# A change to a kernel

A Trainium2 kernel in raw Bass. Each change is traced through the code before it is run; then its result is given, and at the end why.

## The inputs

From the reference program:

~~~python
D_MODEL = 1024
BATCH = 1
SEQ = 256
DEPTH = 2
CHUNK = 64
EPS = 1e-6
ROPE_BASE = 10000.0
RET_HEADS = 4
RET_DIM = 128
RET_VDIM = 128
ATT_HEADS = 8
ATT_DIM = 64
ATT_LEFT_CHUNKS = 8
REL_CLIP = 128
REL_SIZE = CHUNK - 1 + REL_CLIP + 1
SB_HEADS = 16
SB_DIM = 64
SB_BLOCK = 128
N_EXPERTS = 16
N_GROUPS = 4
TOP_K = 2
D_EXPERT = 512
N_EVEN = (DEPTH + 1) // 2
N_ODD = DEPTH // 2
RET_W = RET_HEADS * RET_DIM
RET_VW = RET_HEADS * RET_VDIM
ATT_W = ATT_HEADS * ATT_DIM
EVEN_IN = 2 * RET_W + 2 * RET_VW + 3 * ATT_W
EVEN_MIX = RET_VW + ATT_W
EVEN_SPLITS = (RET_W, 2 * RET_W, 2 * RET_W + RET_VW, 2 * RET_W + 2 * RET_VW,
               2 * RET_W + 2 * RET_VW + ATT_W, 2 * RET_W + 2 * RET_VW + 2 * ATT_W)
SB_W = SB_HEADS * SB_DIM
ODD_IN = 3 * SB_W
HEAD_DIM = 64
N_A_LAYERS = DEPTH // 2
N_B_LAYERS = DEPTH - N_A_LAYERS
MEM_LEN = 256
MEM_HEADS = 4
MEM_W = MEM_HEADS * HEAD_DIM
RWKV_HEADS = (D_MODEL - MEM_W) // HEAD_DIM
RWKV_W = RWKV_HEADS * HEAD_DIM
BLOCK = 128
def setup_inputs(seed=0):
    out = dict(first_inputs(seed))
    for name, value in second_inputs(seed + 1).items():
        if name != "x":
            out[name + "_2"] = value
    return out
def setup_inputs(seed=0):
    import zlib
    import numpy as np
    out = dict(_drawn_inputs(seed))
    spreads = {}
    factors = {'att_q_norm_g': 8.0,
     'att_k_norm_g': 3.64,
     'ffn_pre_norm_2': 4.765,
     'mix_norm_2': 3.517,
     'ffn_post_norm_2': 5.769,
     'mem_norm_2': 8.0,
     'mem_q_norm_2': 8.0,
     'mem_k_norm_2': 8.0,
     'a_w_up_2': 5.368,
     'a_a0_2': 3.176,
     'a_kk_scale_2': 64.0,
     'a_k_a_2': 6.016,
     'a_lnx_g_2': 52.633,
     'a_lnx_b_2': 64.0,
     'b_q_norm_2': 8.0,
     'kv_norm_2': 22.355,
     'kv_k_norm_2': 21.697,
     'rel_bias_2': 17.36}
    for name, (base, spread) in spreads.items():
        noise = np.random.default_rng([zlib.crc32(name.encode()), seed]).standard_normal(out[name].shape)
        drawn = base * np.exp(spread * noise) if base else spread * noise
        out[name] = __import__('jax').numpy.asarray(drawn.astype(out[name].dtype))
    for name, factor in factors.items():
        out[name] = (out[name] * factor).astype(out[name].dtype)
    return out
~~~

## The kernel

This version passes the check below. Parts that the changes do not touch are left out, as marked.

~~~python
from contextlib import ExitStack
import math
import numpy as np
import concourse.bass as bass
from concourse import mybir
F32 = mybir.dt.float32
F32R = mybir.dt.float32r
BF16 = mybir.dt.bfloat16
U32 = mybir.dt.uint32
I32 = mybir.dt.int32
ALU = mybir.AluOpType
ACT = mybir.ActivationFunctionType
AX = mybir.AxisListType
P = 128
T = 256
NT = T // P
# ... lines 17 to 23 left out
CHUNK = 64
# ... lines 25 to 222 left out
SHIFTED = ["n_even", "n_moe0", "n_odd", "n_moe1"]
# ... lines 224 to 229 left out
HT, XN, PROJ, ROWS, WORK = 0, 2048, 4096, 11264, 15360
# ... lines 231 to 236 left out
NORM_OF = {"n_moe0": "even_out", "n_odd": "moe0", "n_moe1": "odd_out", "n_pre0": "moe1", "n_mix0": "pre0",
           "n_post0": "a_out", "n_kv": "post0", "n_mix1": "pre1", "n_post1": "b_out"}
STREAMED = list(NORM_OF)
def squares(nm):
    if nm not in STREAMED:
        return [(t, 0, D, 0, None) for t in range(NT)]
    src = NORM_OF[nm]
# ... lines 244 to 259 left out
def build(nc, a, out):
    ctx = ExitStack()
    with ctx:
        def sb(name, shape, dt=F32):
            return ctx.enter_context(nc.sbuf_tensor(name, shape, dt))
        sems = {}
        def sem(name):
            if name not in sems:
                sems[name] = ctx.enter_context(nc.semaphore(name))
            return sems[name]
        scratch_bias = nc.dram_tensor("bias_rows", [20, 512], F32, kind="Internal").ap()
# ... lines 271 to 292 left out
        psum = ctx.enter_context(nc.psum_tensor("psum", [P, 8, 512], F32))
        def bank(b, n=1):
            return psum[:, b, :] if n == 1 else psum[:, b:b + n, :].rearrange("p b n -> p (b n)")
        def view(off, *dims):
            n = int(np.prod(dims))
            v = pool[:, off:off + n]
            if len(dims) == 2:
                return v.rearrange("p (a b) -> p a b", a=dims[0])
            if len(dims) == 3:
                return v.rearrange("p (a b c) -> p a b c", a=dims[0], b=dims[1])
            return v
        off = 0
        K = {}
# ... lines 306 to 308 left out
        ident = K["ident"]
# ... lines 310 to 410 left out
        slots_a, slots_b = view(HT, KD, T), view(PROJ + ADA_W, KD, P)
# ... lines 412 to 425 left out
        q_mem_a = view(PROJ + 5120, NT, 256)
        F = view(PROJ, SHIFT_TILES, T)
        sh_tmp = [view(PROJ + 5632 + 260 * i, 260) for i in range(4)]
        W = [view(WORK + 1536 * i, 6, T) for i in range(6)]
        Wf = [view(WORK + 1536 * i, 1536) for i in range(6)]
        Fr, Fk, Fv = F[:, 0:6, :], F[:, 6:12, :], F[:, 12:18, :]
        rw_reset = view(XN + D, T)
        rk_cols = view(HT + 1536, 6, 2)
        ka_rest = view(HT + 1548, 6)
        q_mem_t = view(PROJ + 5632, 2, T)
        mem_p = [view(XN, 2, T), view(XN + 1280, 2, T)]
        mem_pt = [view(PROJ + 6144 + 512 * i, 512) for i in range(2)]
        e_up, e_down = view(ROWS, 1536), view(ROWS + 1536, 6, T)
        key_norm = W[5][0:12, 0, :]
        head_spread = view(ROWS, 768)[0:12]
        v_tok, b_tok, k_tok = (view(WORK + 1536 * i, NT, 768) for i in range(3))
        TT = pool[:, ROWS:ROWS + 1536].rearrange("p (i m n) -> p i m n", i=6, m=4)
# ... lines 443 to 452 stand in the diff
        out_m = [
            pool[:, WORK + 4608 + 512 * r:WORK + 5120 + 512 * r].rearrange("p (e w t n) -> p e w t n", e=2, w=2, t=NT)
            for r in range(2)]
        state = pool[:, WORK + 7680:WORK + 8832].rearrange("p (c i n) -> p c i n", c=3, i=6)
        y_r = xn[:, :, 0:768]
        yc = view(WORK + 4608, NT, 768)
        y_add = rwkv_par[:, 0:1536].rearrange("p (t n) -> p t n", t=NT)
        kd_t = view(PROJ, 6, T)
        v_d = view(PROJ + 1536, NT, 768)
        kd = view(WORK, NT, 768)
        q_d = view(PROJ + 3072, NT, D)
        qd_t = view(PROJ + 5120, 8, T)
# ... lines 465 to 467 left out
        def job(kind, h, t):
            half = slice(64 * (h % 2), 64 * (h % 2) + 64)
            halves = [slice(64 * e, 64 * e + 64) for e in range(2)]
            qs, n = slice(P * t, P * t + P), P * (t + 1)
# ... lines 472 to 551 left out
        def _(sp):
# ... lines 553 to 562 left out
            def load(n, src, k):
                s = PL.pieces[n]["slot"]
                sp.dma_start(piece(n).rearrange("p (k n) -> p k n", k=k), src).then_inc(sem(f"landed{s}"), 16)
            def static_piece(n):
# ... lines 567 to 571 left out
                if kind == "ada":
                    src = a["ada_w"][0].rearrange("(p t) n -> p (t n)", t=KD)
                    load(n, src[:, what * PIECE:(what + 1) * PIECE].unsqueeze(1), 1)
                elif kind == "gemm":
                    name, o, cols, k0, ks = what
                    src = {"even_in": a["even_w_in"][0], "even_out": a["even_w_out"][0], "odd_in": a["odd_w_in"][0],
# ... lines 578 to 580 left out
                elif kind == "rwkv":
                    for m, (o, src) in enumerate((
# ... lines 583 to 586 left out
                        sp.dma_start(rows[:, o:o + src.shape[1]], src).then_inc(sem("rwkv_in"), 16)
# ... lines 588 to 590 left out
            def moe(name):
# ... lines 592 to 594 left out
                for n in range(m["first"], m["first"] + 6 * NE):
# ... lines 596 to 602 left out
                    if kind in ("pgate", "pup", "pdown"):
                        w = a[{"pgate": "exp_w_gate", "pup": "exp_w_up", "pdown": "exp_w_down"}[kind]]
                        dst = piece(n).rearrange("p (k e n) -> p k e n", k=2, e=2)
                        for e in range(2):
                            src = w[layer, 4 * group[3] + 2 * c + e]
                            if kind == "pdown":
                                src = src[P * half:P * half + P, :].rearrange("p (h n) -> p h n", h=2)
                            else:
                                src = src.rearrange("(k p) n -> p k n", p=P)[:, 2 * half:2 * half + 2, :]
                            sp.dma_start(dst[:, :, e, :], src).then_inc(sem(f"landed{pc['slot']}"), 16)
# ... lines 613 to 632 left out
        def _(pl):
            pl.dma_start(cact[:, :], a["c"].rearrange("a (p t) -> p (a t)", t=KD)).then_inc(sem("c_in"), 16)
            def mem_weights(layer, half):
                src = a["mem_w_kv_2"][layer].rearrange("(k p) n -> p k n", p=P)[:, 4 * half:4 * half + 4, :]
                pl.dma_start(mem_w[layer][half], src).then_inc(sem("mem_w1" if layer else f"mem_w0{half}"), 16)
# ... lines 638 to 666 left out
            def toeplitz(dst, row, t):
                n = P * (t + 1)
                src = bass.AP(tensor=scratch_bias.tensor, offset=row * 512 + 128 - P * t, ap=[[1, P], [1, n]])
# ... lines 670 to 744 left out
        def flat(v):
            return v if len(v.shape) == 2 else v.rearrange("p a b -> p (a b)")
# ... lines 747 to 781 left out
        def _(pe):
            def transposes(nm, *ready):
                for r in ready:
                    pe.wait_ge(sem(r[0]), r[1])
                for i, (srcs, _) in enumerate(TRS[nm]):
                    B = TR_BASE[nm] + i
# ... lines 788 to 836 left out
            def gemm(nm, beside=None):
# ... lines 838 to 846 left out
                for c in range(g["n"]):
# ... lines 848 to 854 left out
                    for lo, cols, k0, ks in g["parts"][c]:
# ... lines 856 to 858 left out
                        if kind in ("feat", "shift"):
                            for f in range(2):
                                fs, dst = slice(P * f, P * f + P), bank(pair + lo // 256)[:, T * f:T * f + T]
# ... lines 862 to 867 left out
                        else:
                            for t in range(NT):
                                ts, dst = slice(P * t, P * t + P), bank(pair + t)[:, lo:lo + cols]
# ... lines 871 to 1436 left out
            for i in range(6):
                m = pe.matmul(bank(6)[0:12, 0:T], K["head_slide"][:, 10 - 2 * i:22 - 2 * i], W[4][:, i, :], start=i == 0,
# ... lines 1439 to 1468 left out
            for t in range(NT):
                for i in range(6):
                    m = pe.matmul(bank(0)[:, 12 * t + 2 * i:12 * t + 2 * i + 2], W[4][:, i, P * t:P * t + P],
                                  rk_cols[:, i, :], start=True, stop=True)
            m.then_inc(sem("rw_bonus_ps"), 1)
            transposes("rw_b", ("rw_scaled", 2))
            transposes("rw_k", ("rw_scaled", 3))
            pe.wait_ge(sem("rw_scaled"), 4)
            transposed("rw_k")
            halves = [slice(64 * e, 64 * e + 64) for e in range(2)]
# ... lines 1479 to 1570 stand in the diff
                new = (b, half) not in begun
                begun.add((b, half))
                return new
            for i in range(7):
                if i < 6:
                    if i > 0:
                        pe.wait_ge(sem("rw_bk"), i)
                    for w, left in enumerate((W[5], Fk)):
                        for t in range(NT):
                            for q in range(2):
                                tk, o = slice(P * t + 64 * q, P * t + 64 * q + 64), P * w + 64 * t
                                for e in range(2):
                                    m = pe.matmul(bank(4 + e)[halves[q], o:o + 64], left[halves[e], i, tk],
                                                  Fr[halves[e], i, tk], start=True, stop=True)
                                    m_last[e] = m
                    for m in m_last:
# ... lines 1587 to 1589 left out
                    for m4 in range(4):
                        t, o = m4 % 2, 128 * i + 64 * (m4 // 2)
                        for w, right in enumerate((kk_tok, U)):
                            for hq in halves:
                                m = pe.matmul(bank(3)[hq, P * m4 + 64 * w:P * m4 + 64 * w + 64], TT[hq, i, m4, :],
                                              right[hq, t, o:o + 64], start=True, stop=True)
                                m_last[hq.start // 64] = m
                    for m in m_last:
                        m.then_inc(sem("rw_gh_ps"), 1)
                if i >= 1:
# ... lines 1600 to 1607 left out
                    for t in range(NT):
                        for e, q in quarters:
                            m_last[q] = pe.matmul(bank(6 + q)[halves[e], 256 + 64 * t:320 + 64 * t], neg_g[r][halves[q], t, halves[e]],
                                                  out_m[r][halves[q], e, 0, t, :], start=first(6 + q, e), stop=True,
                                                  skip_group_check=True)
                        ahead = [(e, q, slice(P * j + 64 * e, P * j + 64 * e + 64)) for e, q in quarters if 2 * t + q < 3]
                        for e, q, cols in ahead:
                            pe.matmul(bank(6 + q)[halves[e], 64 * t:64 * t + 64], neg_g[r][halves[q], t, halves[e]],
                                      b_tok[halves[q], t, cols], start=False, stop=True, skip_group_check=True)
# ... lines 1617 to 1661 left out
            m_last[0].then_inc(sem("pe_rows"), 1)
# ... lines 1663 to 1665 left out
            m_last[0].then_inc(sem("rw_y_ps"), 1)
# ... lines 1667 to 1707 left out
        def _(act):
# ... lines 1709 to 1719 left out
            def mem_moved(l):
# ... lines 1721 to 1723 left out
                act.activation(mem_keys_tok[:, l], ps[:, :, 0:256], ACT.Copy).then_inc(sem("mem_moved"), 1)
# ... lines 1725 to 1788 left out
            def gemm(nm, last=None, first=None, after=None):
# ... lines 1790 to 1793 left out
                for c in range(g["n"]):
                    G = g["base"] + c
                    kind, dst = gemm_dst(nm, c)
# ... lines 1797 to 1818 left out
                    if kind == "copy":
                        d = dst[:, 0, :]
                        act.activation(d, ps[:, 0:d.shape[1]], ACT.Copy).then_inc(sem("ev_act"), 1)
# ... lines 1822 to 1828 left out
                    elif kind == "shift":
                        for f in range(4):
# ... lines 1831 to 1834 left out
                            act.activation(tmp[:, 1:T + 1], bank(2 * (G % 4) + f // 2)[:, T * (f % 2):T * (f % 2) + T],
                                           ACT.Copy, scale=rcols[:, n:n + 1]).then_inc(sem("shift_mu"), 1)
                    if 2 * c + 4 < count:
                        split_piece(nm, 2 * c + 4, 2 * c + 4)
            def transposes(nm):
                for i, (srcs, dst) in enumerate(TRS[nm]):
                    B = TR_BASE[nm] + i
                    if B % 2 == 0:
                        act.wait_ge(sem("tr_done"), B + 1)
                        src = bank(4 + B % 4)[:, 0:P * len(srcs)]
                        act.activation(dst, src if len(dst.shape) == 2 else src.rearrange("p (t n) -> p t n", t=NT),
                                       ACT.Copy).then_inc(sem("tr_act"), 1)
            def even_turned(nm, some):
                for i in some:
                    B = TR_BASE[nm] + i
# ... lines 1850 to 1852 left out
            def heads_squares(n, parts):
                for dst, v in zip(SQUARED[n], parts):
                    act.activation(dst, v, ACT.Square).then_inc(sem("heads_sq"), 1)
# ... lines 1856 to 1866 left out
            def mix_split(nm, blocks):
                for i in blocks:
                    b, at = MIX[nm][i]
                    act.wait_ge(sem("mix_ps"), MIX_BASE[nm] + i + 1)
                    act.activation(flat(h_hi[:, 2 * b:2 * b + 2, :]), bank(at), ACT.Copy).then_inc(sem("h_split_hi"), 1)
            def swiglu(nm, beside=None):
# ... lines 1873 to 1877 left out
                def low(kind, c, out_):
                    b = 4 if kind == "gate" else 6
                    act.wait_ge(sem("w_used"), U0 + FFN_AT[kind, c] + 1)
                    act.activation(out_, psum[:, b:b + 2, T:2 * T], ACT.Copy).then_inc(sem("low_moved"), 1)
                split(2)
                for c in range(FFN_CHUNKS):
# ... lines 1884 to 1888 left out
                    act.activation(flat(hid[c % 2]), flat(hid[c % 2]), ACT.Silu).then_inc(sem("silu_done"), 1)
# ... lines 1890 to 1894 left out
            def attention(kind, beside=None):
                jobs, base = JOBS[kind], JOB_BASE[kind]
                probs, probs_t = probs_of(kind)
                for j in range(len(jobs) + 1):
                    J = base + j
                    if j < len(jobs):
# ... lines 1901 to 1905 left out
                        src, segs = logits(j, groups), len(groups[0])
                        dst = probs[j % 2]
# ... lines 1908 to 1924 left out
            def row_moved(n, b):
                act.wait_ge(sem("mod_rows"), n)
                act.activation(grow[1][n - 3], bank(b, 2), ACT.Copy).then_inc(sem("mod_rows_in"), 1)
# ... lines 1928 to 1934 left out
            def even_first(c):
# ... lines 1936 to 1942 left out
                if c == 6:
                    for i in range(2):
                        act.wait_ge(sem("ret_pv"), i + 1)
                        act.activation(xn[:, :, T * i:T * i + T].rearrange("p t (h n) -> p h t n", n=P),
                                       bank(4 + i).rearrange("p (h t n) -> p h t n", h=2, t=NT), ACT.Copy).then_inc(sem("ret_moved"), 1)
# ... lines 1948 to 1958 left out
            def beside_att(j):
                if j == 0:
                    act.wait_ge(sem("mod_rows"), 1)
                    act.activation(grow[0][0], bank(6, 2), ACT.Copy).then_inc(sem("mod_rows_in"), 1)
# ... lines 1963 to 1975 left out
            def router(layer):
                act.wait_ge(sem("router_ps"), layer + 1)
                act.activation(rt_sc, bank(4)[:, 0:2 * NE], ACT.Sigmoid).then_inc(sem("router_sig"), 1)
                if layer == 0:
                    act.wait_ge(sem("mod_rows"), 2)
                    act.activation(grow[0][1], bank(0, 2), ACT.Copy).then_inc(sem("mod_rows_in"), 1)
                act.wait_ge(sem("comb_ps"), 2 * layer + 1)
                act.activation(flat(comb_b[:, 0:2, :]), bank(6), ACT.Copy).then_inc(sem("side_act"), 1)
            def moe(nm, norm_nm):
# ... lines 1985 to 2000 left out
                def pair_turned(q):
                    act.wait_ge(sem("pair_hid"), 9 * layer + 4 * q + 3)
                    act.activation(pair_hid_t[q], bank(6), ACT.Copy).then_inc(sem("pair_hid"), 1)
                def pair_out():
                    act.wait_ge(sem("pair_used"), 24 * layer + 24)
                    act.activation(pair_y, bank(6, 2), ACT.Copy).then_inc(sem("pair_hid"), 1)
                for n in range(3):
                    split(n)
                for c in range(WIDE):
# ... lines 2010 to 2014 left out
                    act.activation(flat(hid[c % 2]), bank(4), ACT.Silu).then_inc(sem("silu_done"), 1)
                    if c == 0:
                        split(3)
                        act.wait_ge(sem("sel_T_ps"), 2 * layer + 1)
                        act.activation(flat(sel_t[:, 0:2, :]), bank(6), ACT.Copy).then_inc(sem("side_act"), 1)
# ... lines 2020 to 2045 left out
                def turned(e):
                    act.wait_ge(sem("hid_turned"), SPARSE * layer + e + 1)
                    act.activation(flat(hid_hi[:, e % 2]), bank(2), ACT.Copy).then_inc(sem("hid_round"), 1)
                slots(0)
                slots(1)
                for e in range(SPARSE):
# ... lines 2052 to 2060 left out
                    act.activation(flat(hid[e % 2]), bank(4), ACT.Silu).then_inc(sem("silu_done"), 1)
# ... lines 2062 to 2085 left out
            for s in range(2, 11):
                if s < 8:
                    soft(s)
                if 2 <= s <= 9:
# ... lines 2090 to 2093 left out
                    act.activation(sb_a[p % 3], psum[:, 2 * (p % 3):2 * (p % 3) + 2, 0:384], ACT.Exp).then_inc(sem("sb_exp"), 1)
                if s >= 3:
                    p = s - 3
                    act.wait_ge(sem("sb_pv"), 2 * p + 2)
                    act.activation(h_hi[:, p, :], bank(6 + p % 2)[:, 0:T], ACT.Copy).then_inc(sem("h_split_hi"), 1)
# ... lines 2099 to 2113 left out
            def low_parts():
# ... lines 2115 to 2117 left out
                for i in range(6):
                    m = act.activation(W[4][:, i, :], Fk[:, i, :], ACT.Square, scale=rcols[:, 32 + i:33 + i])
# ... lines 2120 to 2122 left out
            for i in range(6):
                m = act.activation(W[0][:, i, :], bank(i // 2)[:, T * (i % 2):T * (i % 2) + T], ACT.Sigmoid,
                                   bias=rcols[:, 20 + i:21 + i])
            m.then_inc(sem("rw_sig"), 1)
            for i in range(6):
                m = act.activation(W[1][:, i, :], bank(3 + i // 2)[:, T * (i % 2):T * (i % 2) + T], ACT.Sigmoid,
# ... lines 2129 to 2134 left out
            for n in range(3):
                m = act.activation(flat(gate)[:, 512 * n:512 * n + 512], bank((7, 0, 1)[n]), ACT.Copy)
# ... lines 2137 to 2139 left out
            for i in range(6):
                m = act.activation(W[4][:, i, :], W[1][:, i, :], ACT.Identity, scale=rcols[:, 38 + i:39 + i],
# ... lines 2142 to 2144 left out
            def decays(j):
                if j == 1:
                    act.wait_ge(sem("rw_prepared"), 1)
                    act.activation(Wf[0], Wf[0], ACT.Exp, scale=-DECAY).then_inc(sem("rw_dec"), 1)
                elif j == 2:
                    act.activation(e_up, Wf[2], ACT.Exp, scale=DECAY).then_inc(sem("rw_dec"), 1)
                elif j == 3:
                    act.activation(flat(e_down), Wf[2], ACT.Exp, scale=-DECAY).then_inc(sem("rw_dec"), 1)
            attention("mem0", decays)
            for nm in ("rw_v", "rw_kk", "rw_b", "rw_k"):
                transposes(nm)
# ... lines 2156 to 2184 stand in the diff
                    src = bank(3).rearrange("p (e t w n) -> p w t e n", e=2, t=NT, w=2)
                    for w, dst in enumerate((neg_g[i % 2], neg_h[i % 2])):
                        m = act.activation(dst.rearrange("p t (e n) -> p t e n", e=2), src[:, w], ACT.Copy, scale=-1.0)
                    m.then_inc(sem("rw_gh"), 1)
                if i >= 1:
                    j = i - 1
                    act.wait_ge(sem("rw_turn_ps"), 2 * j + 2)
                    act.wait_ge(sem("rw_r"), j + 1)
                    cols = slice(64 * j, 64 * j + 64)
                    act.activation(turn[:, :, 0:3:2, cols], bank(6)[:, 0:T].rearrange("p (w c n) -> p w c n", w=2, c=2),
                                   ACT.Copy)
                    act.activation(turn[:, :, 1, cols], bank(7)[:, 0:T].rearrange("p (w n) -> p w n", w=2)[:, :, 0:64],
                                   ACT.Copy).then_inc(sem("rw_b"), 1)
# ... lines 2198 to 2200 left out
            act.activation(y_r[:, 0, :], bank(0, 3)[:, 0:768], ACT.Copy).then_inc(sem("rw_y"), 1)
            act.wait_ge(sem("rw_y"), 1)
            act.activation(U[:, 0, :], y_r[:, 0, :], ACT.Square).then_inc(sem("rw_ysq"), 1)
# ... lines 2204 to 2206 left out
            act.activation(U[:, 1, :], bank(0, 3)[:, 768:1536], ACT.Square).then_inc(sem("rw_ysq"), 1)
# ... lines 2208 to 2241 left out
        def _(dve):
# ... lines 2243 to 2247 left out
            def diag_of(nm, tiles=range(NT)):
# ... lines 2249 to 2256 left out
                for t in tiles:
# ... lines 2258 to 2266 left out
                    dve.tensor_scalar(norm_diag[:, t, :], ident, rstd[:, t:t + 1], None, ALU.mult).then_inc(sem("norm_xn"), 1)
            def norm(nm):
# ... lines 2269 to 2290 left out
                for k in range(KD):
                    gain = NGAIN[nm][:, k:k + 1]
                    dve.wait_ge(sem("norm_T"), 8 * n + k + 1)
                    if nm in SHIFTED:
                        m4 = 4 * SHIFTED.index(nm) + k // 2 + 1
# ... lines 2296 to 2299 left out
                        dve.wait_ge(sem("norm_act" if k % 2 else "norm_dve"), m4)
# ... lines 2301 to 2306 left out
            def gemm(nm, then=None, first=None, beside=None):
# ... lines 2308 to 2311 left out
                for c in range(g["n"]):
# ... lines 2313 to 2315 left out
                    kind, dst = gemm_dst(nm, c)
# ... lines 2317 to 2372 left out
            def transposes(nm):
                for i, (srcs, dst) in enumerate(TRS[nm]):
                    B = TR_BASE[nm] + i
                    if B % 2 == 1:
                        dve.wait_ge(sem("tr_done"), B + 1)
                        src = bank(4 + B % 4)[:, 0:P * len(srcs)]
# ... lines 2379 to 2453 left out
            def swiglu(nm, then=None, beside=None):
# ... lines 2455 to 2460 left out
                def gate_sum(c):
                    dve.wait_ge(sem("low_moved"), 2 * (L0 + c) + 1)
                    h = hid[c % 2]
                    dve.tensor_tensor(h, h, psum[:, 4:6, 0:T], ALU.add).then_inc(sem("hid_part"), 1)
                def product(c):
# ... lines 2466 to 2472 left out
                    dve.tensor_copy(flat(hid_hi[:, c % 2]), flat(h)).then_inc(sem("hid_round"), 1)
# ... lines 2474 to 2503 left out
            def mod_cols(layer, halves, n):
                dve.wait_ge(sem("mod_cols"), n)
                ps = bank((0, 2, 3)[n - 1])
                for j in halves:
                    cols = ps[:, 0 if layer else 2 * KD * j:2 * KD if layer else 2 * KD * j + 2 * KD]
                    dst = mcols[:, layer, 2 * j:2 * j + 2].rearrange("p j k -> p (j k)")
# ... lines 2510 to 2636 left out
            def router(layer):
# ... lines 2638 to 2716 left out
                dve.tensor_copy(flat(comb_b[:, 2:4, :]), bank(7)).then_inc(sem("side_dve"), 1)
            comb_slots, comb_pairs = small[:, 288:300], small[:, 300:302]
            def moe(nm, norm_nm, then):
# ... lines 2720 to 2724 left out
                def product(c):
# ... lines 2726 to 2728 left out
                    dve.tensor_tensor(flat(h), flat(h), bank(5), ALU.mult).then_inc(sem("hid_part"), 1)
# ... lines 2730 to 2735 left out
                    dve.tensor_copy(flat(hid_hi[:, c % 2]), flat(h)).then_inc(sem("hid_round"), 1)
# ... lines 2737 to 2934 left out
            dve.tensor_copy(head_spread.rearrange("p (h n) -> p h n", h=12), bc(ident[0:12, 0:12].unsqueeze(2), [12, 12, 64]))
# ... lines 2936 to 2940 left out
            def prepare(j):
# ... lines 2942 to 2944 left out
                elif j == 1:
                    dve.wait_ge(sem("rw_sig"), 3)
                    step(dve.tensor_tensor(flat(Fk), flat(Fk), Wf[4], ALU.mult))
                elif j == 2:
                    dve.tensor_tensor(Wf[4], flat(Fr), flat(Fk), ALU.mult).then_inc(sem("rw_prepared"), 1)
# ... lines 2950 to 2957 left out
            for i in range(6):
                m = dve.scalar_tensor_tensor(
                    out=W[3][:, i, :], in0=Fk[:, i, :], scalar=rcols[:, 32 + i:33 + i],
# ... lines 2961 to 2966 left out
            dve.tensor_tensor(flat(Fk), flat(Fk), e_up, ALU.mult).then_inc(sem("rw_scaled"), 1)
            transposes("rw_kk")
            dve.wait_ge(sem("rw_dec"), 3)
            dve.tensor_tensor(flat(Fr), flat(Fr), flat(e_down), ALU.mult)
            transposes("rw_b")
            for c in range(4):
                m = dve.tensor_copy(pend[:, :, c:c + 1], e_down[:, :, 64 * c + 63:64 * c + 64])
            dve.wait_ge(sem("rw_bonus_ps"), 1)
            dve.tensor_copy(bonus, bank(0)[:, 0:24]).then_inc(sem("rw_scaled"), 1)
            transposes("rw_k")
            levels = par[:, 3072:3456].rearrange("p (l n) -> p l n", l=6)
            strict, inc = par[:, 3456:3520], par[:, 3520:3584]
            def tiles(v):
                return v.rearrange("p (m n) -> p m n", n=CHUNK)
            def over(mask, *dims):
# ... lines 2982 to 3006 stand in the diff
                    dve.wait_ge(sem("rw_bk_ps"), 2 * i + 2)
                    dve.tensor_tensor(out_m[i % 2].rearrange("p e w t n -> p e (w t) n"),
                                      psum[:, 4:6, 0:T].rearrange("p e (m n) -> p e m n", m=4), over(inc, 2, 4), ALU.mult)\
                       .then_inc(sem("rw_bk"), 1)
                if i >= 1:
                    dve.wait_ge(sem("rw_turn_ps"), 2 * i)
                    r_t = Fr[:, i - 1, :].rearrange("p (t q n) -> p q t n", t=NT, q=2)
                    dve.tensor_tensor(r_t, r_t, psum[:, 6:8, 256:384].rearrange("p q (t n) -> p q t n", t=NT), ALU.add)\
                       .then_inc(sem("rw_r"), 1)
                if i < 2:
                    by_head = y_add[:, i, :].rearrange("p (h d) -> p h d", h=12)
                    step(dve.tensor_tensor(by_head, v_tok[:, i, :].rearrange("p (h d) -> p h d", h=12),
# ... lines 3019 to 3030 left out
            for c in range(3):
                if c > 0:
                    dve.wait_ge(sem("rw_s_ps"), 2 * c)
                src = bank(3 + c)[:, 0:384] if c else turn[:, 1, 0, :]
                dve.tensor_tensor(state[:, c], src.rearrange("p (i n) -> p i n", i=6),
                                  bc(pend[:, :, c:c + 1], [P, 6, 64]), ALU.mult).then_inc(sem("rw_state"), 1)
            for t in range(NT):
                cols, out_t = slice(12 * t, 12 * t + 12), yc[:, t, :]
                dve.wait_ge(sem("rw_ysq"), t + 1)
                step(dve.tensor_reduce(hss[:, cols], U[:, t, :].rearrange("p (h d) -> p h d", h=12), AX.X, ALU.add))
# ... lines 3041 to 3113 left out
~~~

## The check

Each version is built for the chip and then run in the instruction-level simulator with its race detector on. The run must end, and the outputs must be finite and agree with the reference within bounds. A version can fail by a data race, a semaphore race, a deadlock, NaN or inf, wrong values, a read of memory that it has not written, or a refusal by the build. The simulator fills memory that was never written with NaN and refuses most reads of bytes that still belong to an earlier tile.

## Change 1, to the kernel above

~~~diff
--- before.py
+++ after.py
@@ -443,10 +443,11 @@
         U = view(WORK + 6144, NT, 768)
         gate = view(HT, NT, 768)
         kk_tok = xn[:, :, 0:768]
-        t_lt = [[view(PROJ + 3072 + 512 * r + 256 * s_, 4, CHUNK) for s_ in range(2)] for r in range(2)]
-        t_t = [view(PROJ + 4096 + 256 * s_, 4, CHUNK) for s_ in range(2)]
-        t_x = [view(PROJ + 4608 + 256 * s_, 4, CHUNK) for s_ in range(2)]
-        t_m = [view(PROJ + 5120 + 256 * s_, 4, CHUNK) for s_ in range(2)]
+        t_lt = [[view(PROJ + 3072 + 768 * r + 256 * s_, 4, CHUNK) for s_ in range(3)] for r in range(2)]
+        t_t = [view(PROJ + 4608 + 256 * s_, 4, CHUNK) for s_ in range(3)]
+        t_x = [view(PROJ + 5376 + 256 * s_, 4, CHUNK) for s_ in range(3)]
+        t_m = [view(PROJ + 6144 + 256 * s_, 4, CHUNK) for s_ in range(3)]
+        T_BANK, TT_BANK, X_BANK = (2, 3, 6), (4, 5, 7), (0, 1, 0)
         turn = pool[:, ROWS + 1536:ROWS + 3840].rearrange("p (w c n) -> p w c n", w=2, c=3)
         neg_g = [view(PROJ + 5632 + 512 * r, NT, P) for r in range(2)]
         neg_h = [view(PROJ + 5888 + 512 * r, NT, P) for r in range(2)]
@@ -1479,92 +1480,102 @@
             eye = par[:, 3584:3648]
             four_eye = eye.unsqueeze(1).to_broadcast([P, 4, CHUNK])
             def chunk_products(g, banks, left, right, swapped=False):
-                for s in range(2):
+                for s in range(3):
                     for t in range(NT):
                         for q in range(2):
                             tk, o = slice(P * t + 64 * q, P * t + 64 * q + 64), P * s + 64 * t
                             for e in range(2):
-                                m = pe.matmul(bank(banks[e])[halves[1 - q if swapped else q], o:o + 64], left[halves[e], 2 * g + s, tk],
-                                              right[halves[e], 2 * g + s, tk], start=True, stop=True)
+                                m = pe.matmul(bank(banks[e])[halves[1 - q if swapped else q], o:o + 64], left[halves[e], 3 * g + s, tk],
+                                              right[halves[e], 3 * g + s, tk], start=True, stop=True)
                                 m_last[e] = m
             m_last = [None, None]
             def first_level(g):
-                for s in range(2):
-                    pe.matmul(bank(2 + 2 * s)[:, 0:T], ident, four_eye, start=True, stop=False, skip_group_check=True)
                 chunk_products(g, (0, 1), W[3], W[5])
                 for m in m_last:
                     m.then_inc(sem("rw_x_ps"), 1)
             def later(g):
-                chunk_products(g, (6, 7), W[5], W[3], swapped=True)
+                chunk_products(g, (4, 5), W[5], W[3], swapped=True)
                 for m in m_last:
                     m.then_inc(sem("rw_l_ps"), 1)
+            def seeds(g):
+                for s in range(3):
+                    pe.matmul(bank(T_BANK[s])[:, 0:T], ident, four_eye, start=True, stop=False, skip_group_check=True)
+                for s in range(3):
+                    pe.wait_ge(sem("rw_x"), 18 * g + s + 1)
+                    for q in range(2):
+                        pe.matmul(bank(T_BANK[s])[halves[1 - q], 0:T], eye[halves[q]], flat(t_x[s])[halves[q]], start=False,
+                                  stop=False, skip_group_check=True).then_inc(sem("rw_t_ps"), 1)
+            def transposes_of(g, l, s, both):
+                i = 3 * g + s
+                for m4 in range(4):
+                    cols = slice(64 * m4, 64 * m4 + 64)
+                    if both:
+                        for q in range(2):
+                            m = pe.matmul(bank(T_BANK[s])[halves[1 - q], cols], TT[halves[q], i, m4, :], t_x[s][halves[q], m4, :],
+                                          start=False, stop=l == 4, skip_group_check=True)
+                            if m4 == 3:
+                                m.then_inc(sem("rw_t_ps"), 1)
+                    for q in range(2):
+                        m = pe.matmul(bank(TT_BANK[s])[halves[q], cols], t_x[s][halves[q], m4, :],
+                                      TT[halves[q], i, m4, :] if l else eye[halves[q]], start=False, stop=l == 5,
+                                      skip_group_check=True)
+                        if m4 == 3:
+                            m.then_inc(sem("rw_tt_ps"), 1)
+            def next_blocks(g, l):
+                for s in range(3):
+                    pe.wait_ge(sem("rw_t"), 15 * g + 3 * l + s + 1)
+                    if s == 2:
+                        pe.wait_ge(sem("rw_x"), 18 * g + 3 * l + 4)
+                    for m4 in range(4):
+                        for q in range(2):
+                            m = pe.matmul(bank(X_BANK[s])[halves[q], 64 * m4:64 * m4 + 64], t_lt[g][s][halves[1 - q], m4, :],
+                                          t_t[s][halves[1 - q], m4, :], start=True, stop=True)
+                            m_last[q] = m
+                    for m in m_last:
+                        m.then_inc(sem("rw_x_ps"), 1)
             later(0)
             first_level(0)
-            for g in range(3):
-                for l in range(6):
-                    for s in range(2):
-                        i = 2 * g + s
-                        pe.wait_ge(sem("rw_x"), 12 * g + 2 * l + s + 1)
-                        if l > 0:
-                            pe.wait_ge(sem(f"rw_tt{s}"), 6 * g + l)
-                        if l == 0:
-                            for q in range(2):
-                                pe.matmul(bank(2 + 2 * s)[halves[1 - q], 0:T], eye[halves[q]], flat(t_x[s])[halves[q]], start=False,
-                                          stop=False, skip_group_check=True).then_inc(sem("rw_t_ps"), 1)
-                        if l == 0:
-                            if g > 0:
-                                pe.wait_ge(sem(f"rw_tt{s}"), 6 * g)
-                            pe.matmul(bank(3 + 2 * s)[:, 0:T], ident, four_eye, start=True, stop=False,
-                                      skip_group_check=True)
-                        for m4 in range(4):
-                            cols = slice(64 * m4, 64 * m4 + 64)
-                            if 0 < l < 5:
-                                for q in range(2):
-                                    m = pe.matmul(bank(2 + 2 * s)[halves[1 - q], cols], TT[halves[q], i, m4, :],
-                                                  t_x[s][halves[q], m4, :], start=False, stop=l == 4, skip_group_check=True)
-                                    if m4 == 3:
-                                        m.then_inc(sem("rw_t_ps"), 1)
-                            for q in range(2):
-                                m = pe.matmul(bank(3 + 2 * s)[halves[q], cols], t_x[s][halves[q], m4, :],
-                                              TT[halves[q], i, m4, :] if l else eye[halves[q]], start=False, stop=l == 5,
-                                              skip_group_check=True)
-                                if m4 == 3:
-                                    m.then_inc(sem("rw_tt_ps"), 1)
+            for g in range(2):
+                seeds(g)
+                pe.wait_ge(sem("rw_lt"), 3 * g + 3)
+                chunk_products(g, (4, 5), Fk, W[3])
+                for m in m_last:
+                    m.then_inc(sem("rw_l_ps"), 1)
+                next_blocks(g, 0)
+                pe.wait_ge(sem("rw_m"), 3 * g + 3)
+                if g > 0:
+                    pe.wait_ge(sem("rw_tt1"), 12 * g)
+                for s in range(3):
+                    pe.matmul(bank(TT_BANK[s])[:, 0:T], ident, four_eye, start=True, stop=False, skip_group_check=True)
+                    transposes_of(g, 0, s, False)
+                for l in range(1, 6):
+                    for s in range(3):
+                        pe.wait_ge(sem("rw_x"), 18 * g + 3 * l + s + 1)
+                        if s == 0:
+                            pe.wait_ge(sem("rw_tt0"), 6 * g + l)
+                        else:
+                            pe.wait_ge(sem("rw_tt1"), 12 * g + 2 * l + s - 2)
+                        transposes_of(g, l, s, l < 5)
                     if l < 5:
-                        if l == 0:
-                            pe.wait_ge(sem("rw_lt"), 2 * g + 2)
-                        for s in range(2):
-                            pe.wait_ge(sem("rw_t"), 10 * g + 2 * l + s + 1)
-                            for m4 in range(4):
-                                for q in range(2):
-                                    m = pe.matmul(bank(s)[halves[q], 64 * m4:64 * m4 + 64], t_lt[g % 2][s][halves[1 - q], m4, :],
-                                                  t_t[s][halves[1 - q], m4, :], start=True, stop=True)
-                                    m_last[q] = m
-                            for m in m_last:
-                                m.then_inc(sem("rw_x_ps"), 1)
-                    if l == 0:
-                        chunk_products(g, (6, 7), Fk, W[3])
-                        for m in m_last:
-                            m.then_inc(sem("rw_l_ps"), 1)
-                    if l == 2:
-                        pe.wait_ge(sem("rw_m"), 2 * g + 2)
-                        for s in range(2):
-                            i = 2 * g + s
-                            for m4 in range(4):
-                                for hq in halves:
-                                    v = v_tok[hq, m4 % 2, P * i + 64 * (m4 // 2):P * i + 64 * (m4 // 2) + 64]
-                                    m = pe.matmul(bank(6 + s)[hq, 64 * m4:64 * m4 + 64], t_m[s][hq, m4, :], v,
-                                                  start=True, stop=True)
-                                    m_last[hq.start // 64] = m
-                            for m in m_last:
-                                m.then_inc(sem("rw_u_ps"), 1)
-                    if l == 4 and g < 2:
-                        pe.wait_ge(sem("rw_u"), 2 * g + 2)
-                        later(g + 1)
-                    if l == 5 and g < 2:
-                        first_level(g + 1)
-            pe.wait_ge(sem("rw_tt0"), 18)
-            pe.wait_ge(sem("rw_tt1"), 18)
+                        next_blocks(g, l)
+                if g == 0:
+                    first_level(1)
+                for s in range(3):
+                    i = 3 * g + s
+                    for m4 in range(4):
+                        for hq in halves:
+                            v = v_tok[hq, m4 % 2, P * i + 64 * (m4 // 2):P * i + 64 * (m4 // 2) + 64]
+                            m = pe.matmul(bank(T_BANK[s])[hq, 64 * m4:64 * m4 + 64], t_m[s][hq, m4, :], v, start=True, stop=True)
+                            m_last[hq.start // 64] = m
+                    for m in m_last:
+                        m.then_inc(sem("rw_u_ps"), 1)
+                if g == 0:
+                    pe.wait_ge(sem("rw_tt0"), 6)
+                    pe.wait_ge(sem("rw_tt1"), 12)
+                    later(1)
+                    pe.wait_ge(sem("rw_u"), 3)
+            pe.wait_ge(sem("rw_tt0"), 12)
+            pe.wait_ge(sem("rw_tt1"), 24)
             pe.wait_ge(sem("rw_u"), 6)
             y_ps, begun = bank(0, 3), set()
             def first(b, half):
@@ -2156,29 +2167,27 @@
             halves = [slice(64 * e, 64 * e + 64) for e in range(2)]
             def later(g):
                 act.wait_ge(sem("rw_l_ps"), 4 * g + 2)
-                for s in range(2):
-                    act.activation(t_lt[g % 2][s].rearrange("p (e t) n -> p e (t n)", e=2),
-                                   psum[:, 6:8, P * s:P * s + P], ACT.Copy).then_inc(sem("rw_lt"), 1)
+                for s in range(3):
+                    act.activation(t_lt[g][s].rearrange("p (e t) n -> p e (t n)", e=2),
+                                   psum[:, 4:6, P * s:P * s + P], ACT.Copy).then_inc(sem("rw_lt"), 1)
             later(0)
-            for g in range(3):
+            for g in range(2):
                 for l in range(6):
-                    for s in range(2):
-                        i = 2 * g + s
-                        if l < 5:
-                            act.wait_ge(sem("rw_t_ps"), 20 * g + 4 * l + 2 * s + 2)
-                            act.activation(flat(t_t[s]), bank(2 + 2 * s)[:, 0:T], ACT.Copy).then_inc(sem("rw_t"), 1)
-                        if s == 1:
-                            act.wait_ge(sem("rw_tt_ps"), 24 * g + 4 * l + 4)
-                            act.activation(flat(TT[:, i]), bank(5)[:, 0:T], ACT.Copy).then_inc(sem("rw_tt1"), 1)
-                    if l == 3:
-                        for s in range(2):
-                            i = 2 * g + s
-                            act.wait_ge(sem("rw_u_ps"), 2 * i + 2)
-                            act.activation(U[:, :, P * i:P * i + P].rearrange("p t (e n) -> p t e n", e=2),
-                                           bank(6 + s)[:, 0:T].rearrange("p (e t n) -> p t e n", e=2, t=NT), ACT.Copy)\
-                               .then_inc(sem("rw_u"), 1)
-                    if l == 5 and g < 2:
-                        later(g + 1)
+                    if l < 5:
+                        for s in range(3):
+                            act.wait_ge(sem("rw_t_ps"), 30 * g + 6 * l + 2 * s + 2)
+                            act.activation(flat(t_t[s]), bank(T_BANK[s])[:, 0:T], ACT.Copy).then_inc(sem("rw_t"), 1)
+                    for s in (1, 2):
+                        act.wait_ge(sem("rw_tt_ps"), 36 * g + 6 * l + 2 * s + 2)
+                        act.activation(flat(TT[:, 3 * g + s]), bank(TT_BANK[s])[:, 0:T], ACT.Copy).then_inc(sem("rw_tt1"), 1)
+                for s in range(3):
+                    i = 3 * g + s
+                    act.wait_ge(sem("rw_u_ps"), 2 * i + 2)
+                    act.activation(U[:, :, P * i:P * i + P].rearrange("p t (e n) -> p t e n", e=2),
+                                   bank(T_BANK[s])[:, 0:T].rearrange("p (e t n) -> p t e n", e=2, t=NT), ACT.Copy)\
+                       .then_inc(sem("rw_u"), 1)
+                if g == 0:
+                    later(1)
             for i in range(7):
                 if i < 6:
                     act.wait_ge(sem("rw_gh_ps"), 2 * i + 2)
@@ -2982,25 +2991,29 @@
                 for _ in dims:
                     mask = mask.unsqueeze(1)
                 return bc(mask, [P, *dims, CHUNK])
-            for g in range(3):
-                for l in range(6):
-                    for s in range(2):
-                        if l == 0:
-                            dve.wait_ge(sem("rw_x_ps"), 22 * g + 2)
-                            src = psum[:, 0:2, P * s:P * s + P].rearrange("p e (t n) -> p e t n", t=NT)
-                            dst, mask = t_x[s].rearrange("p (e t) n -> p e t n", e=2), over(levels[:, 0, :], 2, NT)
-                        else:
-                            dve.wait_ge(sem("rw_x_ps"), 22 * g + 4 * l + 2 * s)
-                            src, dst, mask = tiles(bank(s)[:, 0:T]), t_x[s], over(levels[:, l, :], 4)
-                        dve.tensor_tensor(dst, src, mask, ALU.mult).then_inc(sem("rw_x"), 1)
-                    dve.wait_ge(sem("rw_tt_ps"), 24 * g + 4 * l + 2)
-                    dve.tensor_copy(flat(TT[:, 2 * g]), bank(3)[:, 0:T]).then_inc(sem("rw_tt0"), 1)
+            for g in range(2):
+                for s in range(3):
+                    dve.wait_ge(sem("rw_x_ps"), 32 * g + 2)
+                    dve.tensor_tensor(t_x[s].rearrange("p (e t) n -> p e t n", e=2),
+                                      psum[:, 0:2, P * s:P * s + P].rearrange("p e (t n) -> p e t n", t=NT),
+                                      over(levels[:, 0, :], 2, NT), ALU.mult).then_inc(sem("rw_x"), 1)
+                dve.wait_ge(sem("rw_l_ps"), 4 * g + 4)
+                for s in range(3):
+                    dve.tensor_tensor(t_m[s].rearrange("p (e t) n -> p e t n", e=2),
+                                      psum[:, 4:6, P * s:P * s + P].rearrange("p e (t n) -> p e t n", t=NT),
+                                      over(strict, 2, NT), ALU.mult).then_inc(sem("rw_m"), 1)
+                for l in range(1, 6):
+                    for s in range(3):
+                        dve.wait_ge(sem("rw_x_ps"), 32 * g + 6 * l + 2 * s - 2)
+                        if l == 1:
+                            dve.wait_ge(sem("rw_t"), 15 * g + 3)
+                        dve.tensor_tensor(t_x[s], tiles(bank(X_BANK[s])[:, 0:T]), over(levels[:, l, :], 4), ALU.mult)\
+                           .then_inc(sem("rw_x"), 1)
                     if l == 1:
-                        dve.wait_ge(sem("rw_l_ps"), 4 * g + 4)
-                        for s in range(2):
-                            src = psum[:, 6:8, P * s:P * s + P].rearrange("p e (t n) -> p e t n", t=NT)
-                            dve.tensor_tensor(t_m[s].rearrange("p (e t) n -> p e t n", e=2), src, over(strict, 2, NT),
-                                              ALU.mult).then_inc(sem("rw_m"), 1)
+                        dve.wait_ge(sem("rw_tt_ps"), 36 * g + 2)
+                        dve.tensor_copy(flat(TT[:, 3 * g]), bank(TT_BANK[0])[:, 0:T]).then_inc(sem("rw_tt0"), 1)
+                    dve.wait_ge(sem("rw_tt_ps"), 36 * g + 6 * l + 2)
+                    dve.tensor_copy(flat(TT[:, 3 * g]), bank(TT_BANK[0])[:, 0:T]).then_inc(sem("rw_tt0"), 1)
             dve.wait_ge(sem("rw_gate"), 2)
             for i in range(7):
                 if i < 6:
~~~

### Trace

1. Hunks in order.
- Views: `t_lt`, `t_t`, `t_x`, `t_m` go to three slots, PROJ+3072 to PROJ+6912. New names `T_BANK` (2,3,6), `TT_BANK` (4,5,7), `X_BANK` (0,1,0).
- PE: three groups of two become two groups of three. Adds `seeds`, `transposes_of` and `next_blocks`; `later` moves to banks 4,5; counts of `rw_x`, `rw_t`, `rw_x_ps`, `rw_t_ps`, `rw_tt_ps`, `rw_lt`, `rw_m`, `rw_u`, `rw_tt0`, `rw_tt1` are rebuilt.
- ACT: copies `t_lt`, `t_t`, `TT` (s = 1, 2) and `U`.
- DVE: masks into `t_x` and `t_m`, copies `TT` for s = 0. The level-0 `TT` copy now comes after the level-1 masks.

2. Views. `t_lt` takes 3072..4608, `t_t` 4608..5376, `t_x` 5376..6144 and `t_m` 6144..6912. PROJ holds 11264 − 4096 = 7168 columns, so all fit. Does `neg_g[0]` (5632..5888) meet `t_x[1]`, `neg_h[0]` meet `t_x[2]`, and `neg_g[1]`, `neg_h[1]` meet `t_m`? They do. ACT writes them after `rw_gh_ps`, raised by PE after `pe.wait_ge(sem("rw_tt1"), 24)` and `rw_u` 6, hence after PE's last reads of these tiles. The overlap is closed. `q_mem_t` (5632..6144) and `mem_pt` (6144..7168) are also covered. ACT runs `attention("mem0", decays)` before these transposes, but PE's attention call is left out, so nothing is concluded there.

3. PE, g = 0, start. `later(0)` fills banks 4,5 up to column 384, and `rw_l_ps` becomes 2. `first_level(0)` fills banks 0,1, and `rw_x_ps` becomes 2. The wait inside `transposed("rw_k")`, which would free banks 4,5, is not printed.
DVE passes `rw_x_ps >= 2` and writes level 0 into `t_x[0..2]`, so `rw_x` is 3. `seeds(0)` opens banks 2,3,6, waits `rw_x` 1, 2, 3 and adds the `t_x` level-0 blocks; `rw_t_ps` reaches 6.
PE waits `rw_lt` 3, so ACT is done with banks 4,5, then writes the Fk products there; `rw_l_ps` is 4. DVE writes `t_m` and `rw_m` becomes 3. No deadlock so far.

4. `next_blocks(0, 0)`. s = 0 waits `rw_t` 1 and writes bank 0, whose level-0 readers finished at `rw_x` 3; `rw_x_ps` becomes 4. s = 1 writes bank 1, and `rw_x_ps` becomes 6. s = 2 reuses bank 0, so it waits `pe.wait_ge(sem("rw_x"), 18 * g + 3 * l + 4)`, that is `rw_x` 4.
Who supplies the fourth `rw_x`? DVE at l = 1, s = 0 needs `rw_x_ps >= 32*0 + 6 + 0 - 2 = 4` and `rw_t >= 3`. ACT gives the latter, since `rw_t_ps` is 6. So the wait can be met, and the bank-0 reuse is ordered.

5. What does that fourth increment write? `dve.tensor_tensor(t_x[s], tiles(bank(X_BANK[s])[:, 0:T]), over(levels[:, l, :], 4), ALU.mult)` puts level 1 into `t_x[0]`. Each s has one `t_x` tile, so level 0 of s = 0 is gone at that point.
Does PE still need level 0? After `next_blocks(g, 0)` comes `transposes_of(g, 0, s, False)`, which multiplies `t_x[s][halves[q], m4, :]` with `eye[halves[q]]` into the `TT` bank. That is meant to be identity plus the level-0 transpose. The removed loop issued this matmul before the next-block products, so `rw_x_ps` covered its read. In the new order it follows them.

6. s = 0: PE cannot reach `transposes_of(0, 0, 0, False)` before `rw_x` 4, so it reads level 1 in place of level 0 on every schedule. That access is ordered but wrong: `TT[0]` lacks its level-0 term and has level 1 in its place. The same T recurrence uses `TT` at l = 1, so the error spreads.

7. s = 1 and s = 2: are the writes held off by anything? DVE's level-1 write to `t_x[1]` waits `rw_x_ps >= 6`, the one to `t_x[2]` waits 8. Both come from `next_blocks(0, 0)`, ahead of `transposes_of(0, 0, 1, False)` on PE. `rw_t >= 3` follows only the `seeds` matmuls.
DVE's first wait on `rw_tt_ps` (`36 * g + 2`) sits after all three level-1 writes. On the other side, PE's waits before the reads are `rw_m` 3, which DVE raised before the level-1 writes, and `rw_x` 4. The next `rw_x` waits (4, 5, 6) are in the l = 1 loop, after the level-0 reads.
So PE's read of `t_x[1]` and DVE's write of the same bytes have no edge either way; the same holds for `t_x[2]`. The Trainium skill's architecture page says engines synchronize only through semaphores and that unsynced access to the same memory is a hazard. This is a data race in SBUF, in the first group.

8. Do the remaining counts hang before or after that? Per group `rw_x_ps` gains 2 + 5·6 = 32, `rw_t_ps` 6 + 4·6 = 30, `rw_tt_ps` 36, `rw_x` 18, `rw_t` 15 and `rw_l_ps` 4. These match the constants.
Middle trip l = 2, g = 0: PE s = 0 waits `rw_x` 7 and `rw_tt0` 2; s = 1 waits `rw_tt1` 3; s = 2 waits `rw_tt1` 4. DVE and ACT supply each after the l = 1 `rw_tt_ps` values 8, 10 and 12. `next_blocks(0, 1)` s = 2 waits `rw_x` 7, which DVE reaches after its `rw_tt_ps` 8 copy, already issued by PE. No cycle.

9. End of g = 0. `first_level(1)` writes banks 0,1 after `rw_x` 18. The U products write T banks after ACT's l = 4 copies, covered by `rw_t` 15 in `next_blocks(0, 4)`. `later(1)` waits `rw_tt0` 6 and `rw_tt1` 12 before touching banks 4,5. `seeds(1)` follows `rw_u` 3.
g = 1 repeats the order of step 7: level-1 masks at `rw_x_ps` 36, 38, 40 against level-0 `t_x` reads issued later. The last waits, `rw_tt0` 12 and `rw_tt1` 24, are met.

10. Weighing. Two faults share one cause, the move of the level-0 transposes behind `next_blocks(g, 0)`. The `t_x[0]` read gives wrong finite values, visible only once outputs are compared. The unordered read and write of `t_x[1]` and `t_x[2]` is there on every schedule and is what the race detector should meet while the run is still going. No deadlock or illegal operand was found in the printed lines. The forecast is a data race on `t_x`, with wrong values behind it.

Verdict before the run: it fails with a data race (chance of passing: 4 in 100).

### Result

The version failed with a data race.

~~~text
RaceCondition: Single-core race (core 0)
READ(pool) without proper synchronization with prior op WRITE(pool) which is DVE instruction #935, but this READ is only synchronized with DVE instructions through #934.
Prior Instruction I-19216 : DVE TensorTensor wait:S[rw_t]>=3 out=[dt.float32@pool_set+9728:[[24576, 128], [1, 256]]] in=[dt.float32@psum_set+512:[[4096, 128], [1, 256]], dt.float32@ring_set+3136:[[6144, 128], [0, 4], [1, 64]]] op=AluOpType.mult  update:S[rw_x]++1
Current Instruction I-9242 :  PE Matmult out=[dt.float32@psum_set+2560:[[4096, 64], [1, 64]]] in=[dt.float32@ring_set+3584:[[6144, 64], [1, 64]], dt.float32@pool_set+9728:[[24576, 64], [1, 64]]] start_tensor_calc=False stop_tensor_calc=False tile_size=(64, 64) tile_position=(0, 0) 
~~~

## Trying a fix

Step 7 found this race: `pool_set+9728` is `t_x[1]`, written by DVE #935 from bank 1; the PE read into `psum_set+2560`, bank 5, is `transposes_of(0, 0, 1, False)`. The level-0 transposes must precede `next_blocks(g, 0)`, which also mends step 6's `t_x[0]`.

~~~diff
--- before.py
+++ after.py
@@ -1542,5 +1542,4 @@
                 for m in m_last:
                     m.then_inc(sem("rw_l_ps"), 1)
-                next_blocks(g, 0)
                 pe.wait_ge(sem("rw_m"), 3 * g + 3)
                 if g > 0:
@@ -1549,4 +1548,5 @@
                     pe.matmul(bank(TT_BANK[s])[:, 0:T], ident, four_eye, start=True, stop=False, skip_group_check=True)
                     transposes_of(g, 0, s, False)
+                next_blocks(g, 0)
                 for l in range(1, 6):
                     for s in range(3):
~~~

Each `rw_x_ps` count that DVE's level-1 writes await now comes after all level-0 reads of `t_x`. No count changes. The earlier `rw_m` wait can be met: DVE writes `t_m` needing only `rw_l_ps` and level-0 `rw_x_ps`, before any level-1 wait. The s = 2 wait for `rw_x` 4 still gets its increment from s = 0. The remaining risk is a bank or buffer still in use in left-out lines. Chance of passing: 88 in 100.

The patched version passed the check.

The run confirms that both level-0 faults are gone from the simulated program; the patched version was not run on a chip. The patch cures the fault. It gives up issuing `next_blocks(g, 0)` ahead of the `rw_m` wait and the transposes. A DVE wait on `rw_tt_ps` before level 1 would not do instead: PE's `rw_x` wait for s = 2 would deadlock with it.

## Why change 1 failed

The deciding rule, that engines synchronize only through semaphores, is from the Trainium skill's architecture page. The skill's TensorE page adds that matmuls complete in program order, so a `rw_x_ps` increment covers the reads issued before it. The removed code had that protection: its eye transposes stood before the next-block products. A chip would be harmed: for `t_x[0]` the code itself forces PE to read level 1.

The trace in hindsight. The forecast was right. Step 7 decided it, and it holds: before PE's `t_x[1]` read the waits on DVE's writes go no further than `rw_x` 4 and `rw_m` 3, while the level-1 write waits `rw_x_ps` 6. The counts of step 8 and the values 36, 38 and 40 of step 9 also hold.

The second fault, the ordered but wrong `t_x[0]` read of step 6, was never run to a comparison by itself. The patched version does not have it, since its transposes come first, and its outputs agree with the reference. That run also ended without a deadlock, with every count of steps 8 and 9 unchanged. The left-out lines of steps 2 and 3, PE's attention call and the `transposed` wait, remain unread; the passing run raised no fault from them.

To carry over. When products that release the overwrite of a single-slot tile are moved earlier on one engine, list every other read of that tile's old contents on that engine. Check that each still comes before the semaphore increment that lets the writer go, or that the writer also waits for it by another semaphore.
